# A change to a kernel

A Trainium2 kernel in raw Bass. Each change is traced through the code before it is run; then its result is given, and at the end why.

## The inputs

From the reference program:

~~~python
D_MODEL = 1024
BATCH = 1
SEQ = 128
DEPTH = 2
DEC_BATCH = 1
DEC_SEQ = 256
PAST_LEN = 128
GRID_W = 64
N_MIXERS = 2
N_A_LAYERS = (DEPTH + 1) // 2
N_B_LAYERS = DEPTH // 2
A_HEAD_DIM = 64
A_HEADS = D_MODEL // A_HEAD_DIM
A_KV_HEADS = 4
B_HEAD_DIM = 64
B_HEADS = D_MODEL // (2 * B_HEAD_DIM)
N_EXPERTS = 16
N_GROUPS = 4
EXPERTS_PER_GROUP = N_EXPERTS // N_GROUPS
TOP_K = 2
D_EXPERT = 512
N_MOD = 6
ROPE_THETA = 10000.0
Q_BLOCK = 128
EPS = 1e-6
kernel_name = 'hybrid_diffusion_gqa_diffattn_grouped_moe_step'
_drawn_inputs = setup_inputs
def setup_inputs(seed: int = 0) -> dict:
    key = jax.random.key(seed)
    ks = jax.random.split(key, 32)
    f32 = jnp.float32
    nrm = lambda k, shape, s: jax.random.normal(k, shape, f32) * s
    D = D_MODEL
    return {
        'x_prompt': nrm(ks[0], (BATCH, SEQ, D), 1.0),
        'x_sample': nrm(ks[1], (DEC_BATCH, DEC_SEQ, D), 1.0),
        'cache_k_a': nrm(ks[2], (DEC_BATCH, N_A_LAYERS, PAST_LEN, A_KV_HEADS, A_HEAD_DIM), 1.0),
        'cache_v_a': nrm(ks[3], (DEC_BATCH, N_A_LAYERS, PAST_LEN, A_KV_HEADS, A_HEAD_DIM), 1.0),
        'cache_k_b': nrm(ks[4], (DEC_BATCH, N_B_LAYERS, PAST_LEN, B_HEADS, 2, B_HEAD_DIM), 1.0),
        'cache_v_b': nrm(ks[5], (DEC_BATCH, N_B_LAYERS, PAST_LEN, B_HEADS, 2 * B_HEAD_DIM), 1.0),
        'c': nrm(ks[6], (DEC_BATCH, D), 1.0),
        'c_ctx': nrm(ks[7], (D,), 1.0),
        'w_mod': nrm(ks[8], (DEPTH, D, N_MOD * D), 0.5 * D ** -0.5),
        'b_mod': nrm(ks[9], (DEPTH, N_MOD * D), 0.02),
        'g_attn': 1.0 + nrm(ks[10], (DEPTH, D), 0.02),
        'g_ffn': 1.0 + nrm(ks[11], (DEPTH, D), 0.02),
        'w_qkv_a': nrm(ks[12], (N_A_LAYERS, D, (A_HEADS + 2 * A_KV_HEADS) * A_HEAD_DIM), D ** -0.5),
        'w_o_a': nrm(ks[13], (N_A_LAYERS, A_HEADS * A_HEAD_DIM, D), (A_HEADS * A_HEAD_DIM) ** -0.5),
        'g_q_a': 1.0 + nrm(ks[14], (N_A_LAYERS, A_HEAD_DIM), 0.02),
        'g_k_a': 1.0 + nrm(ks[15], (N_A_LAYERS, A_HEAD_DIM), 0.02),
        'w_qkv_b': nrm(ks[16], (N_B_LAYERS, D, 3 * D), D ** -0.5),
        'w_o_b': nrm(ks[17], (N_B_LAYERS, D, D), D ** -0.5),
        'lam_q1': nrm(ks[18], (N_B_LAYERS, B_HEAD_DIM), 0.1),
        'lam_k1': nrm(ks[19], (N_B_LAYERS, B_HEAD_DIM), 0.1),
        'lam_q2': nrm(ks[20], (N_B_LAYERS, B_HEAD_DIM), 0.1),
        'lam_k2': nrm(ks[21], (N_B_LAYERS, B_HEAD_DIM), 0.1),
        'g_sub_b': 1.0 + nrm(ks[22], (N_B_LAYERS, 2 * B_HEAD_DIM), 0.02),
        'w_router': nrm(ks[23], (D, N_EXPERTS), D ** -0.5),
        'b_router': nrm(ks[24], (N_EXPERTS,), 0.01),
        'w_gate': nrm(ks[25], (DEPTH, N_EXPERTS, D, D_EXPERT), D ** -0.5),
        'w_up': nrm(ks[26], (DEPTH, N_EXPERTS, D, D_EXPERT), D ** -0.5),
        'w_down': nrm(ks[27], (DEPTH, N_EXPERTS, D_EXPERT, D), D_EXPERT ** -0.5),
        'g_final': 1.0 + nrm(ks[28], (D,), 0.02),
    }
def setup_inputs(seed=0):
    import zlib
    import numpy as np
    out = dict(_drawn_inputs(seed))
    spreads = {}
    factors = {'g_attn': 2.943,
     'g_q_a': 8.0,
     'g_k_a': 3.014,
     'lam_q2': 2.893,
     'lam_k2': 2.685,
     'g_sub_b': 25.651,
     'g_final': 7.495,
     'cache_k_a': 8.0,
     'cache_v_a': 8.0,
     'cache_k_b': 8.0,
     'cache_v_b': 8.0}
    for name, (base, spread) in spreads.items():
        noise = np.random.default_rng([zlib.crc32(name.encode()), seed]).standard_normal(out[name].shape)
        drawn = base * np.exp(spread * noise) if base else spread * noise
        out[name] = __import__('jax').numpy.asarray(drawn.astype(out[name].dtype))
    for name, factor in factors.items():
        out[name] = (out[name] * factor).astype(out[name].dtype)
    return out
~~~

## The kernel

This version passes the check below. Parts that the changes do not touch are left out, as marked.

~~~python
from contextlib import ExitStack
import numpy as np
import concourse.bass as bass
from concourse import mybir
F32 = mybir.dt.float32
I32 = mybir.dt.int32
ALU = mybir.AluOpType
ACT = mybir.ActivationFunctionType
X = mybir.AxisListType.X
P = 128
D = 1024
NT = 3
KC = D // P
E = 16
NG = 4
GRID_W = 64
CAP = 64
XT = (2 * NT * P - 1) // CAP
TILES = E + XT
EPS = 1e-6
SLOT = 4096
NSLOT = 6
DEEP = 3
N_MOD = 6
# ... lines 25 to 31 stand in the diff
    c[:, C_UP:C_UP + P] = np.triu(np.ones((P, P)), 1)
    c[:, C_ONE:C_ONE + P] = 1.0
    inv = np.power(np.float32(10000.0), -np.arange(0, 32, 2, dtype=np.float32) / np.float32(32))
    for t in range(2):
        tok = np.arange(P) + P * t
        row = (tok // GRID_W).astype(np.float32)[:, None] * inv
        col = (tok % GRID_W).astype(np.float32)[:, None] * inv
        c[:, C_COS + 64 * t:C_COS + 64 * (t + 1)] = np.concatenate([np.cos(row)] * 2 + [np.cos(col)] * 2, 1)
        c[:, C_SIN + 64 * t:C_SIN + 64 * (t + 1)] = np.concatenate(
            [-np.sin(row), np.sin(row), -np.sin(col), np.sin(col)], 1)
    c[:, C_REVE:C_REVE + E] = E - np.arange(E)
# ... lines 43 to 48 stand in the diff
        def sb(name, shape, dt=F32):
            return ctx.enter_context(nc.sbuf_tensor(name, shape, dt))
        sems = {}
        def S(name):
            if name not in sems:
                sems[name] = ctx.enter_context(nc.semaphore(name))
            return sems[name]
        FIRST = dict(mod_ps=12, mod_sb=12, mod_stored=64, ld_cols=32, ld_gate_attn=32, ld_cache=32, xn_ready=3,
                     xn_turned=6, mod_bias=32, hT_dve=3, hT_act=3, qkv_done=9, qkv_copied=9, qk_ready=3, qk_turned=10, qkT_dve=5,
# ... lines 58 to 67 stand in the diff
        def at(name, l, n):
            if name.endswith("_more"):
# ... lines 70 to 75 stand in the diff
        gate_bc = sb("gate_bc", [P, 2, D])
        cf = sb("cf", [P, C_N])
        modsb = sb("modsb", [P, 12, P])
        cs = sb("cs", [P, KC, 32])
        cvec = sb("cvec", [P, 2, KC])
        gcol = sb("gcol", [P, 2, KC])
        colp = sb("colp", [P, 2, 2, KC])
        a1 = sb("a1", [P, 2, KC])
        wr = sb("wr", [P, KC, E])
        br = sb("br", [P, E])
        gqk = sb("gqk", [P, 2, 64])
        rope_qk = sb("rope_qk", [P, 2, 2, 2, 64])
        gsub = sb("gsub", [P, P])
        small = sb("small", [P, 16])
        ss = sb("ss", [P, 64])
        rs = sb("rs", [P, 64])
        nm = sb("nm", [P, 2, 2])
        sm = sb("sm", [P, 4, 2])
        rsm = sb("rsm", [P, 4, 2])
# ... lines 95 to 100 stand in the diff
        PS = ctx.enter_context(nc.psum_tensor("PS", [P, 8, 512], F32))
        ident = cf[:, C_ID:C_ID + P]
        upper = cf[:, C_UP:C_UP + P]
        ones = cf[:, C_ONE:C_ONE + P]
# ... lines 105 to 108 left out
        hT = r1.rearrange("p (k n) -> p k n", k=KC)
        qT = r1.rearrange("p (k n) -> p k n", k=KC)
# ... lines 111 to 113 left out
        oT = r3.rearrange("p (k n) -> p k n", k=KC)
        v = work[:, W_V:W_V + 4096].rearrange("p (t n) -> p t n", t=4)
        kc = gate_bc[:, 0, :]
        kT = work[:, W_KT:W_KT + 4096].rearrange("p (k n) -> p k n", k=KC)
# ... lines 118 to 126 left out
        hperm = r1.rearrange("p (t n) -> p t n", t=NT)
# ... lines 128 to 131 left out
        W_E, W_S = 3072, 3072 + 3 * SLOT
        xTp = gate_flat[:, 0:1024].rearrange("p (k n) -> p k n", k=KC)
        sg = gate_flat[:, 1024:1536].rearrange("p (b n) -> p b n", b=2)
        hE = gate_flat[:, 1536:2048].rearrange("p (b n) -> p b n", b=2)
        xTx = work[:, W_S:W_S + 512].rearrange("p (k n) -> p k n", k=KC)
        hTt = work[:, W_S + 512:W_S + 1024].rearrange("p (b c n) -> p b c n", b=2, c=2)
        ys = work[:, W_S + 1024:W_S + 2560].rearrange("p (b n) -> p b n", b=3)
        hotp = work[:, W_S + 2560:W_S + 2944].rearrange("p (t n) -> p t n", t=NT)
# ... lines 140 to 146 stand in the diff
        def plan():
            jobs, n = [], 0
            def add(kind, l, j):
                nonlocal n
                jobs.append((kind, l, j, n % NSLOT, n // NSLOT))
# ... lines 152 to 168 left out
        for kind, l, j, s, _u in jobs:
# ... lines 170 to 175 left out
        for n, (kind, l, j) in enumerate(jobs_b):
# ... lines 177 to 179 left out
        w_ready = [S(f"w_ready{s}") for s in range(3 * DEEP)]
# ... lines 181 to 188 left out
        def _(sp):
            freed = [None] * NSLOT
            def load(kind, l, j):
# ... lines 192 to 196 left out
                sp.dma_start(ring[:, s, :].rearrange("p (k n) -> p k n", k=KC), chunk_src(src, j)).then_inc(w_ready[s], 16)
            def expert(l, e, par, before):
                for m, w in enumerate((t_["w_gate"], t_["w_up"], t_["w_down"])):
                    src = w[l, bass.ds(e, 1)]
                    sp.wait_ge(*before(m))
                    if m < 2:
                        sp.dma_start(wE[par][:, m, :],
                                     src.rearrange("a (p k) n -> (a p) (k n)", k=KC)).then_inc(w_ready[3 * par + m], 16)
                    else:
                        sp.dma_start(wE[par][:, m, :].rearrange("p (q n) -> p q n", q=4),
                                     src.rearrange("a (q p) n -> p (a q) n", p=P)).then_inc(w_ready[3 * par + m], 16)
# ... lines 208 to 221 left out
            sp.dma_start(cvec[:, 0, :], t_["c_ctx"].rearrange("(p k) -> p k", k=KC)).then_inc(S("ld_c"), 16)
            sp.dma_start(cvec[:, 1, :], t_["c"][0].rearrange("(p k) -> p k", k=KC)).then_inc(S("ld_c"), 16)
            sp.dma_start(x[:, 0, :], t_["x_prompt"][0]).then_inc(S("ld_x"), 16)
            sp.dma_start(x[:, 1:3, :], t_["x_sample"][0].rearrange("(t p) n -> p t n", p=P)).then_inc(S("ld_x"), 16)
            sp.dma_start(cf[:], t_["consts"]).then_inc(S("ld_const"), 16)
# ... lines 227 to 233 left out
            sp.wait_ge(S("ld_y2"), 32)
# ... lines 235 to 238 left out
        def _(pool):
# ... lines 240 to 245 left out
            for l in range(2):
                pool.dma_start(gcol[:, l, :], t_["g_attn"][l].rearrange("(p k) -> p k", k=KC)).then_inc(S("ld_par"), 16)
# ... lines 248 to 252 left out
            pool.dma_start(wr[:], t_["w_router"].rearrange("(p k) e -> p k e", k=KC)).then_inc(S("ld_par"), 16)
            pool.dma_start(br[:], bc(t_["b_router"])).then_inc(S("ld_par"), 16)
            def mod_store(l, part):
# ... lines 256 to 258 left out
                for vec in range(2):
                    pool.dma_start(mod_d[l, vec].rearrange("(n g c) -> g n c", g=4, c=P)[:, lo:hi, :],
                                   modsb[vec:P:32, lo:hi, :], accum_op=ALU.add).then_inc(S("mod_stored"), 16)
            def mod_cols(l):
                pool.wait_ge(*at("mod_stored", l, 32 if l == 0 else 64))
                for vec in range(2):
                    pool.dma_start(colp[:, vec, :, :],
                                   mod_d[l, vec, 0:2 * D].rearrange("(m p k) -> p m k", m=2, k=KC)).then_inc(S("ld_cols"), 16)
            def row_bc(dst, l, vec, m, sem):
                pool.dma_start(dst, bc(mod_d[l, vec, m * D:(m + 1) * D])).then_inc(S(sem), 16)
# ... lines 269 to 281 left out
            def ffn_rows(l):
                pool.wait_ge(*at("o_done", l, 24))
                for vec in range(2):
                    row_bc(gate_bc[:, vec, :], l, vec, 2, "ld_gate_attn")
                pool.dma_start(gbc, bc(t_["g_ffn"][l])).then_inc(S("ld_rows"), 16)
# ... lines 287 to 299 stand in the diff
                    row_bc(gate_bc[:, vec, :], l, vec, 5, "ld_gate_ffn")
                pool.wait_ge(*at("rows_ready", l, 1))
                pool.wait_ge(*at("y_stored", l, 1))
                for t in range(NT):
                    for k in range(2):
                        pool.indirect_dma_start(yk[:, NT * k + t, :], None, y_d,
                                                bass.IndirectOffsetOnAxis(ap=rti[:, NT * k + t:NT * k + t + 1], axis=0)
                                                ).then_inc(S(f"ld_y{t}"), 16)
            mod_store(0, 0)
            mod_cols(0)
# ... lines 310 to 313 left out
            pool.dma_start(y_d[E * CAP:].rearrange("r n -> (r n)").rearrange("(p c n) -> p c n", p=P, n=512),
                           zero.unsqueeze(1).to_broadcast([P, XT, 512])).then_inc(S("y_cleared"), 16)
            mod_store(1, 0)
# ... lines 317 to 327 stand in the diff
                dst = t_["y_prompt"] if t == 0 else t_["y_sample"][P * (t - 1):P * t, :]
                pool.dma_start(dst, yk[:, t, :]).then_inc(S("y_out"), 16)
            pool.wait_ge(S("y_out"), 16 * NT)
# ... lines 331 to 341 left out
        QK_BANK = (1, 3, 5, 6)
# ... lines 343 to 353 left out
        def _(pe):
            def slot_ready(kind, l, j):
                s, u = place[(kind, l, j)]
                pe.wait_ge(w_ready[s], 16 * (u + 1))
                return s
            def mod_slot(l, j):
# ... lines 360 to 364 left out
                for k in range(KC):
                    for g in range(4):
                        mm = pe.matmul(PS[32 * g:32 * g + 32, 7, 0:P], cs[:, k, :],
                                       ring[:, s, 512 * k + P * g:512 * k + P * (g + 1)], start=(k == 0), stop=(k == KC - 1))
                mm.then_inc(S("mod_ps"), 1)
            def norm_transposes(l, t):
                pe.wait_ge(*at("xn_ready", l, t + 1))
                for half in range(2):
                    g = 2 * t + half
                    for c in range(4):
                        tr = pe.transpose(PS[:, g, P * c:P * (c + 1)], xn[:, t, 4 * half + c::KC], ident)
                    tr.then_inc(S("xn_turned"), 1)
            def project(l, kind, nslots, lhs, ready, then=None):
                for j in range(nslots):
                    s = slot_ready(kind, l, j)
                    for t in range(NT):
# ... lines 381 to 383 left out
                        else:
                            pe.wait_ge(*at(f"{kind}_copied", l, n - NT + 1))
                        for k in range(KC):
                            mm = pe.matmul(PS[:, 2 * t, :], lhs[:, k, P * t:P * (t + 1)], ring[:, s, 512 * k:512 * (k + 1)],
                                           start=(k == 0), stop=(k == KC - 1))
                        mm.then_inc(S(f"{kind}_done"), 1)
                        if then and j == nslots - 1 and t:
                            then(t - 1)
            def hT_ready(l):
                def f(t):
# ... lines 394 to 396 left out
                    pe.wait_ge(*at("hT_dve", l, t + 1))
                    pe.wait_ge(*at("hT_act", l, t + 1))
                return f
            def qk_transposes(l):
                pe.wait_ge(*at("ld_cache", l, 32))
                for n, (what, b, a, cnt) in enumerate(qk_groups(l)):
# ... lines 403 to 410 left out
                    for c in range(cnt):
# ... lines 412 to 416 left out
                        tr = pe.transpose(PS[:, QK_BANK[n % 4], P * c:P * (c + 1)], src, ident)
                    tr.then_inc(S("qk_turned"), 1)
            def scores(l, i):
# ... lines 420 to 428 left out
                for m in range(2):
                    mm = pe.matmul(PS[:, 2 * (i % 2) + m, 0:nk], qT[64 * m:64 * m + 64, pr, P * t:P * (t + 1)],
                                   kT[64 * m:64 * m + 64, pr // 4 if l == 0 else pr, kcols(t)], start=True, stop=True)
                mm.then_inc(S("s_done"), 1)
            def turn_p(l, i):
# ... lines 434 to 440 left out
                for m in range(2 if l == 0 else 1):
                    for c in range(len(blocks_of(t))):
                        tr = pe.transpose(PS[:, pT_bank(l, i, m), P * c:P * (c + 1)], pr_[:, i % 2, m, P * c:P * (c + 1)], ident)
                tr.then_inc(S("p_turned"), 1)
            def times_v(l, i):
# ... lines 446 to 452 left out
                for m in range(2 if l == 0 else 1):
                    for c, b in enumerate(bl):
# ... lines 455 to 459 left out
                        mm = pe.matmul(out, ptt[:, i % 2, m, P * c:P * (c + 1)], vals, start=(c == 0), stop=(c == len(bl) - 1))
                mm.then_inc(S("o_done"), 1)
# ... lines 462 to 472 left out
            def o_transposes(l):
                for g in range(6):
                    t, half = g // 2, g % 2
                    pe.wait_ge(*(at("o_copied", 0, 8 * (t + 1)) if l == 0 else (S("o_ready"), t + 1)))
                    for c in range(4):
                        tr = pe.transpose(PS[:, g, P * c:P * (c + 1)], q[:, t, 4 * half + c::KC], ident)
                    tr.then_inc(S("o_turned"), 1)
# ... lines 480 to 484 left out
            def logits(l, t):
                pe.wait_ge(*at("h_ready", l, t + 1))
                B = (1, 3) if t % 2 == 0 else (5, 7)
                if t == 2:
                    pe.wait_ge(*at("hr_dve", l, 1))
                    pe.wait_ge(*at("hr_act", l, 1))
                for half in range(2):
                    for c in range(4):
                        tr = pe.transpose(PS[:, B[half], P * c:P * (c + 1)],
                                          hperm[:, t, P * (4 * half + c):P * (4 * half + c + 1)], ident)
                    tr.then_inc(S("hr_turned"), 1)
                pe.wait_ge(*at("hr_dve", l, t + 1))
                pe.wait_ge(*at("hr_act", l, t + 1))
                for k in range(KC):
                    mm = pe.matmul(PS[:, 6, E * t:E * (t + 1)], hTr[:, t % 2, k // 4, P * (k % 4):P * (k % 4 + 1)], wr[:, k, :],
                                   start=(k == 0), stop=(k == KC - 1))
                mm.then_inc(S("logits"), 1)
            def ranks(l):
                pe.wait_ge(*at("oh_ready", l, 1))
                pe.matmul(PS[:, 2, 0:48], upper, R(0, 48), start=True, stop=True)
                pe.matmul(PS[:, 2, 64:112], ones, R(0, 48), start=True, stop=True).then_inc(S("ranks"), 1)
            def experts(l):
                base = moe_base[l]
                def tag(b):
                    return "more" if b else "main"
                def pick_pair(nth):
                    pe.wait_ge(*at("one_hot_main", l, nth))
                    for k in range(KC):
                        for t in range(NT):
# ... lines 514 to 538 stand in the diff
                def turn_h(b, nth):
                    pe.wait_ge(*at(f"h_{tag(b)}", l, nth))
# ... lines 541 to 551 stand in the diff
                                           hTt[:, b, f % 2, 64 * (f // 2):64 * (f // 2) + 64],
                                           w[:, 1024 * f + 512 * g:1024 * f + 512 * (g + 1)], start=(f == 0), stop=(f == 3))
                    mm.then_inc(tile_sem(f"down_{tag(b)}", l), 1)
                pick_pair(1)
# ... lines 556 to 588 stand in the diff
                    mod_slot(0, 1)
                    pe.wait_ge(S("ld_const"), 16)
                    for t in range(NT):
                        norm_transposes(0, t)
# ... lines 593 to 604 left out
                project(l, "wo", 2, oT, oT_ready(l), lambda t, l=l: logits(l, t))
                if l == 0:
                    pe.wait_ge(*at("hr_act", 0, 2))
# ... lines 608 to 616 left out
        def _(dve):
            chain = [0]
            def link(ins):
                chain[0] += 1
                ins.then_inc(S("dve_chain"), 1)
                dve.wait_ge(S("dve_chain"), chain[0])
            def done(ins, sem, n):
                sem = S(sem) if isinstance(sem, str) else sem
                ins.then_inc(sem, 1)
                dve.wait_ge(sem, n)
# ... lines 627 to 636 left out
            def cols(l):
                dve.wait_ge(*at("ld_cols", l, 32))
                dve.wait_ge(S("ld_par"), 16 * 11)
                for vec in range(2):
                    ins = dve.scalar_tensor_tensor(a1[:, vec, :], colp[:, vec, 1, :], 1.0, gcol[:, l, :], ALU.add, ALU.mult)
                ins.then_inc(S("a1_ready" if l == 0 else "a1_ready_b"), 1)
                dve.wait_ge(S("a1_ready" if l == 0 else "a1_ready_b"), 1)
            def hT_even(l, t):
# ... lines 645 to 649 left out
                ins.then_inc(S("hT_dve"), 1)
            def rope_tables():
                link(dve.tensor_scalar(gqk[:, 0, :], gqk[:, 0, :], 0.125, None, ALU.mult))
                for w in range(2):
                    for t in range(2):
# ... lines 655 to 659 left out
                        for f in range(2):
                            ins = dve.tensor_tensor(o4[:, :, f, :], s4[:, :, f, :], g4[:, :, 1 - f, :], ALU.mult)
# ... lines 662 to 664 left out
            def rope(dst, nh, cos, sin, end=link):
# ... lines 666 to 670 left out
                for rc in range(2):
                    for f in range(2):
                        sn = sin[:, 32 * rc + 16 * f:32 * rc + 16 * f + 16]
                        ins = dve.tensor_tensor(t5[:, rc::2, f, :], s5[:, rc::2, 1 - f, :],
# ... lines 675 to 750 left out
            def sub_norm(t):
                dve.wait_ge(S("o_squared"), 8 * (t + 1))
                rstd(8, 1.0 / P, 8 * t)
                for h in range(8):
                    ins = dve.scalar_tensor_tensor(q[:, t, P * h:P * (h + 1)], q[:, t, P * h:P * (h + 1)],
# ... lines 756 to 776 left out
            def attn_to_ffn(l):
                dve.wait_ge(*at("ld_gate_attn", l, 32))
                for j in range(2):
                    if j == 1:
                        dve.wait_ge(*at("ld_rows", l, 80))
                        for vec in range(2):
                            ins = dve.scalar_tensor_tensor(sbc[:, vec, 1, :], sbc[:, vec, 1, :], 1.0, gbc, ALU.add, ALU.mult)
                        link(ins)
                    for t in range(NT):
                        n = NT * j + t
                        dve.wait_ge(*at("wo_done", l, n + 1))
                        done(dve.tensor_tensor(tmp2[:, 0:512], PS[:, 2 * t, :], gate_bc[:, min(t, 1), 512 * j:512 * (j + 1)],
                                               ALU.mult), *at("wo_copied", l, n + 1))
                        done(dve.tensor_tensor(x[:, t, 512 * j:512 * (j + 1)], x[:, t, 512 * j:512 * (j + 1)], tmp2[:, 0:512],
# ... lines 791 to 793 left out
            def norm_ffn(l, t):
                dve.wait_ge(*at("sq_ffn", l, t + 1))
                rstd(1, 1.0 / D, t)
                vec = min(t, 1)
                out = hperm[:, t, :].rearrange("p (k a) -> p a k", k=KC)
                link(dve.scalar_tensor_tensor(tmp1[:], x[:, t, :], rs[:, t:t + 1], sbc[:, vec, 1, :], ALU.mult, ALU.mult))
                done(dve.tensor_tensor(out, tmp1.rearrange("p (a k) -> p a k", k=KC),
                                       sbc[:, vec, 0, :].rearrange("p (a k) -> p a k", k=KC), ALU.add), *at("h_ready", l, t + 1))
                dve.wait_ge(*at("hr_turned", l, 2 * t + 1))
                if t == 2:
                    dve.wait_ge(*at("logits", l, 1))
                dve.tensor_copy(hTr[:, t % 2, 0, :], PS[:, 1 if t % 2 == 0 else 5, :]).then_inc(S("hr_dve"), 1)
            def one_hot(out, ranks):
# ... lines 807 to 816 stand in the diff
                sg_, m_ = R(48, 48), R(96, 48)
                p6 = R(144, 72).rearrange("p (g c) -> p g c", g=12)
                t3 = lambda ap, n: ap.rearrange("p (t e) -> p t e", t=n)
                oh1, oh2 = R(216, 48), R(264, 48)
                cand = R(312, 48)
                tot = R(640, 48)
# ... lines 823 to 830 left out
                dve.tensor_tensor(t3(sg_, 3), t3(PS[:, 6, 0:48], 3), br[:].unsqueeze(1).to_broadcast([P, 3, E]),
                                  ALU.add).then_inc(S("lg_ready"), 1)
                dve.wait_ge(*at("sig_ready", l, 1))
# ... lines 834 to 843 left out
                link(dve.tensor_tensor(t3(ing, 3), t3(t0, 3), gm.unsqueeze(2).to_broadcast([P, 3, NG]), ALU.is_equal))
                dve.tensor_scalar(t0, ing, 4.0, -4.0, ALU.mult, ALU.add)
                link(dve.tensor_tensor(t3(m_, 12), s4, ing.unsqueeze(2).to_broadcast([P, 12, 4]), ALU.mult))
                link(dve.tensor_tensor(t3(m_, 12), t3(m_, 12), t0.unsqueeze(2).to_broadcast([P, 12, 4]), ALU.add))
                for k, o in enumerate((oh1, oh2)):
                    vk, ck = vv[:, 3 * k:3 * k + 3], cc[:, 3 * k:3 * k + 3]
                    link(dve.tensor_reduce(vk, t3(m_, 3), X, ALU.max))
                    link(dve.tensor_tensor(t3(cand, 3), t3(m_, 3), vk.unsqueeze(2).to_broadcast([P, 3, E]), ALU.is_equal))
                    link(dve.tensor_tensor(t3(cand, 3), t3(cand, 3),
                                           cf[:, C_REVE:C_REVE + E].unsqueeze(1).to_broadcast([P, 3, E]), ALU.mult))
                    link(dve.tensor_reduce(ck, t3(cand, 3), X, ALU.max))
                    link(dve.tensor_tensor(t3(o, 3), t3(cand, 3), ck.unsqueeze(2).to_broadcast([P, 3, E]), ALU.is_equal))
                    if k == 0:
                        link(dve.scalar_tensor_tensor(m_, o, -8.0, m_, ALU.mult, ALU.add))
                dve.tensor_tensor(oh, oh1, oh2, ALU.add).then_inc(S("oh_ready"), 1)
                dve.wait_ge(*at("ranks", l, 1))
                dve.tensor_copy(rk, PS[:, 2, 0:48])
                link(dve.tensor_copy(tot, PS[:, 2, 64:112]))
                dve.tensor_tensor(rk[:, 16:32], rk[:, 16:32], tot[:, 0:16], ALU.add)
                link(dve.tensor_tensor(c1, tot[:, 0:16], tot[:, 16:32], ALU.add))
# ... lines 864 to 870 stand in the diff
                c16 = cmp_.rearrange("p (e c) -> p e c", e=E)
                link(dve.tensor_tensor(c16, cnt.unsqueeze(2).to_broadcast([P, E, 5]),
                                       thr.unsqueeze(1).to_broadcast([P, E, 5]), ALU.is_gt))
                link(dve.tensor_reduce(pref[:, 16:32], c16, X, ALU.add))
                dve.tensor_copy(nxi[:], pref[:, 16:32]).then_inc(S("nx_ready"), 1)
            def rows(l):
                oh = R(0, 48)
                t3 = lambda ap, n: ap.rearrange("p (t e) -> p t e", t=n)
# ... lines 879 to 884 left out
                thr = cf[:, C_THR:C_THR + 5]
# ... lines 886 to 894 left out
                dve.wait_ge(*at("nx_ready", l, 1))
# ... lines 896 to 905 left out
                link(dve.scalar_tensor_tensor(tl, jj, float(E - 1), bs, ALU.add, ALU.add))
# ... lines 907 to 910 left out
                link(dve.scalar_tensor_tensor(rr, jj, -float(CAP), rr, ALU.mult, ALU.add))
                link(dve.scalar_tensor_tensor(tl, tl, float(CAP), rr, ALU.mult, ALU.add))
                dve.tensor_copy(rti[:], tl).then_inc(S("rows_ready"), 1)
            def experts(l):
# ... lines 915 to 918 left out
                def tag(b):
                    return "more" if b else "main"
                def take_pair(nth):
# ... lines 922 to 930 stand in the diff
                                      ALU.mult).then_inc(tile_sem(f"h_{tag(b)}", l), 1)
                def take_hT(b, nth):
# ... lines 933 to 943 stand in the diff
                            dve.wait_ge(tile_sem("rank_more", l), dve.snap(seen))
                            dve.tensor_scalar(rkx[:], rkx[:], -float(CAP), None, ALU.add).then_inc(tile_sem("rank_more", l), 1)
                            dve.reg_add(seen, seen, 1)
                            dve.wait_ge(tile_sem("rank_more", l), dve.snap(seen))
                            one_hot(hotx.unsqueeze(1), rkx[:].unsqueeze(1)).then_inc(tile_sem("one_hot_more", l), 1)
                            take_further(reg + 1)
                            gated(1, reg + 1)
                            take_hT(1, reg + 1)
                            dve.reg_add(more, more, 1)
                        dve.nop()
# ... lines 954 to 975 stand in the diff
                                              yk[:, t, :], ALU.mult, ALU.add))
                link(dve.tensor_tensor(yk[:, t, :], yk[:, t, :], gate_bc[:, min(t, 1), :], ALU.mult))
                done(dve.tensor_tensor(x[:, t, :], x[:, t, :], yk[:, t, :], ALU.add), *at("x_moe", l, t + 1))
            def last_norm(t):
                dve.wait_ge(S("sq_final"), t + 1)
                rstd(1, 1.0 / D, t)
                dve.scalar_tensor_tensor(yk[:, t, :], x[:, t, :], rs[:, t:t + 1], gfin,
# ... lines 983 to 991 left out
            lam0 = 0.8 - 0.6 * float(np.exp(-0.3))
# ... lines 993 to 1031 left out
        def _(act):
# ... lines 1033 to 1035 left out
            def scale_y(l, t):
                act.wait_ge(*at(f"ld_y{t}", l, 32))
                act.activation(yk[:, t, :], yk[:, t, :], ACT.Identity, scale=small[:, 8 + t:9 + t]).then_inc(S("y_scaled"), 1)
# ... lines 1039 to 1043 left out
            def take_mod(l, j):
# ... lines 1045 to 1047 left out
                act.copy(modsb[:, j, :], PS[:, 7, 0:P]).then_inc(S("mod_sb"), 1)
            def hT_odd(l):
                act.wait_ge(S("a1_ready" if l == 0 else "a1_ready_b"), 1)
                for g in range(1, 6, 2):
# ... lines 1052 to 1057 left out
                    ins.then_inc(S("hT_act"), 1)
# ... lines 1059 to 1138 left out
            def route(l):
                for t in range(NT):
# ... lines 1141 to 1147 left out
                    if t == 2:
                        act.wait_ge(*at("logits", l, 1))
                    act.copy(hTr[:, t % 2, 1, :], PS[:, 3 if t % 2 == 0 else 7, :]).then_inc(S("hr_act"), 1)
                act.wait_ge(*at("lg_ready", l, 1))
                act.activation(R(48, 48), R(48, 48), ACT.Sigmoid).then_inc(S("sig_ready"), 1)
            def experts(l):
                act.wait_ge(*at("nx_ready", l, 1))
# ... lines 1155 to 1157 left out
                HALVES = 32
                act.copy(ss[0:1, 20:21], cf[0:1, 0:1]).then_inc(S("y_main"), 1)
                act.copy(ss[0:1, 21:22], cf[0:1, 0:1]).then_inc(tile_sem("y_more", l), 1)
                act.copy(ss[0:1, 22:23], cf[0:1, 0:1]).then_inc(tile_sem("y_stored_more", l), HALVES)
                def tag(b):
                    return "more" if b else "main"
                def silu(b, nth):
                    act.wait_ge(*at(f"gu_{tag(b)}", l, nth))
                    act.activation(sg[:, b, :], PS[:, 4 * b + 1, 0:256], ACT.Silu).then_inc(tile_sem(f"silu_{tag(b)}", l), 1)
                y_rows = y_d.rearrange("(c s) (g n) -> c g s n", s=CAP, g=2)
                def take_y(b, buf, nth, c, sem):
# ... lines 1169 to 1179 stand in the diff
                            silu(1, reg + 1)
                            act.wait_ge(tile_sem("y_stored_more", l), reg * HALVES + HALVES)
                            take_y(1, 2, reg + 1, reg + E, tile_sem("y_stored_more", l))
                            act.reg_add(more, more, 1)
# ... lines 1184 to 1203 stand in the diff
                    act.wait_ge(*at(f"y_stored{par}", l, HALVES * E // 2))
                act.wait_ge(tile_sem("y_stored_more", l), act.snap(more) * HALVES + HALVES)
                act.copy(ss[0:1, 23:24], cf[0:1, 0:1]).then_inc(S("y_stored"), 1)
# ... lines 1207 to 1268 left out
~~~

## The check

Each version is built for the chip and then run in the instruction-level simulator with its race detector on. The run must end, and the outputs must be finite and agree with the reference within bounds. A version can fail by a data race, a semaphore race, a deadlock, NaN or inf, wrong values, a read of memory that it has not written, or a refusal by the build. The simulator fills memory that was never written with NaN and refuses most reads of bytes that still belong to an earlier tile.

## Change 1, to the kernel above

~~~diff
--- before.py
+++ after.py
@@ -25,7 +25,8 @@
 C_ID, C_UP, C_ONE = 0, 128, 256
 C_COS, C_SIN = 384, 512
 C_REVE, C_REVG, C_THR, C_IOTA = 640, 656, 660, 665
-C_N = C_IOTA + CAP
+C_TOK = C_IOTA + CAP
+C_N = C_TOK + NT
 def shape_constants():
     c = np.zeros((P, C_N), np.float32)
     c[:, C_ID:C_ID + P] = np.eye(P)
@@ -43,6 +44,7 @@
     c[:, C_REVG:C_REVG + NG] = NG - np.arange(NG)
     c[:, C_THR:C_THR + 5] = CAP * np.arange(1, 6)
     c[:, C_IOTA:C_IOTA + CAP] = np.arange(CAP)
+    c[:, C_TOK:C_TOK + NT] = np.arange(P)[:, None] + P * np.arange(NT)
     return c
 def hybrid_step_kernel(nc, t_):
     with ExitStack() as ctx:
@@ -58,10 +60,11 @@
                      qkT_act=5, state_out=32, s_done=24, nm_ready=24, p_ready=24, p_turned=24, pT_act=24, pT_dve=24,
                      o_done=24, o_copied=24, o_ready=3, o_turned=6, oT_dve=3, oT_act=3, wo_done=6, wo_copied=6, x_attn=6,
                      sq_attn=3, sq_ffn=3, ld_rows=80, ld_gate_ffn=32, h_ready=3, hr_turned=6, hr_dve=3,
-                     hr_act=3, logits=3, lg_ready=1, sig_ready=1, oh_ready=1, ranks=1, nx_ready=1, rows_ready=1,
+                     hr_act=3, logits=3, lg_ready=1, sig_ready=1, oh_ready=1, ranks=1, nx_ready=1, ranks_ready=1, rows_ready=1,
                      x_moe=3, y_main=E + 1, y_stored=1, y_stored0=16 * E, y_stored1=16 * E, ld_y0=32, ld_y1=32,
-                     ld_y2=32, y_scaled=3)
-        FIRST |= {f"{x}_main": E // 2 for x in ("rank", "one_hot", "x_picked", "xT")}
+                     ld_y2=32, y_scaled=3, h_stored=48, idx_main=E // 2 - 1, idx_ready=E // 2 - 1,
+                     x_rows=16 * (E // 2 - 1))
+        FIRST |= {f"{x}_main": E // 2 for x in ("one_hot", "x_picked", "xT")}
         FIRST |= {f"{x}_main": E for x in ("gu", "silu", "h", "h_turned", "hT", "down")}
         def tile_sem(name, l):
             return S(f"{name}{l}") if name.endswith("_more") else S(name)
@@ -70,6 +73,7 @@
                 return tile_sem(name, l), n
             return S(name), n + (FIRST[name] if l == 1 else 0)
         mod_d = nc.dram_tensor("mod_scratch", [2, 2, N_MOD * D], F32, kind="Internal").ap()
+        h_d = nc.dram_tensor("h_scratch", [NT * P, D], F32, kind="Internal").ap()
         y_d = nc.dram_tensor("y_scratch", [TILES * CAP, D], F32, kind="Internal").ap()
         ring = sb("ring", [P, NSLOT, SLOT])
         x = sb("x", [P, NT, D])
@@ -95,6 +99,7 @@
         work = sb("work", [P, 19456])
         rti = sb("rti", [P, 6], I32)
         nxi = sb("nxi", [P, E], I32)
+        idxi = sb("idxi", [P, E // 2], I32)
         rkm = sb("rkm", [P, E * NT])
         rkp = sb("rkp", [P, 2 * NT])
         rkx = sb("rkx", [P, NT])
@@ -140,7 +145,9 @@
         hotx = work[:, W_S + 2944:W_S + 3136].rearrange("p (t n) -> p t n", t=NT)
         wE = [ring[:, 0:3, :], ring[:, 3:6, :], work[:, W_E:W_S].rearrange("p (m n) -> p m n", m=3)]
         yk = work[:, 0:6144].rearrange("p (j n) -> p j n", j=6)
-        gfin = modsb[:].rearrange("p a b -> p (a b)")[:, 0:D]
+        gfin = ring[:, 3, 0:D]
+        xrow = modsb[:].rearrange("p a b -> p (a b)")[:, 0:D]
+        xro = modsb[:].rearrange("p a b -> p (a b)")[:, D:D + 512]
         rt = work[:, W_S + 3136:W_S + 4096]
         def R(a, n):
             return rt[:, a:a + n]
@@ -287,13 +294,29 @@
                 for vec in range(2):
                     row_bc(sbc[:, vec, 0, :], l, vec, 3, "ld_rows")
                     row_bc(sbc[:, vec, 1, :], l, vec, 4, "ld_rows")
+            def store_h(l):
+                for t in range(NT):
+                    pool.wait_ge(*at("h_ready", l, t + 1))
+                    pool.dma_start(h_d[P * t:P * (t + 1), :], hperm[:, t, :]).then_inc(S("h_stored"), 16)
+            def gather_x(l, pair):
+                pool.wait_ge(*at("idx_ready", l, pair))
+                pool.wait_ge(*at("x_picked_main", l, pair))
+                pool.indirect_dma_start(xrow, None, h_d,
+                                        bass.IndirectOffsetOnAxis(ap=idxi[:, pair:pair + 1], axis=0)
+                                        ).then_inc(S("x_rows"), 16)
             def moe_dmas(l):
                 if l == 0:
                     mod_store(1, 1)
-                    pool.wait_ge(*at("hT_act", 0, 3))
-                    pool.wait_ge(*at("hT_dve", 0, 3))
-                    mod_cols(1)
                     pool.wait_ge(S("mod_stored"), 128)
+                pool.wait_ge(*at("h_stored", l, 48))
+                for pair in range(1, E // 2):
+                    gather_x(l, pair)
+                    if l == 0 and pair == 1:
+                        pool.wait_ge(*at("hT_act", 0, 3))
+                        pool.wait_ge(*at("hT_dve", 0, 3))
+                        mod_cols(1)
+                if l == 1:
+                    pool.wait_ge(*at("gu_main", 1, E - 2))
                     pool.dma_start(gfin, bc(t_["g_final"])).then_inc(S("ld_gf"), 16)
                 pool.wait_ge(*at("hT_main", l, E))
                 for vec in range(2):
@@ -317,11 +340,13 @@
             pool.wait_ge(*at("mod_stored", 0, 64))
             pool.wait_ge(S("y_cleared"), 16)
             ffn_rows(0)
+            store_h(0)
             moe_dmas(0)
             pool.wait_ge(*at("x_moe", 0, 3))
             cache(1)
             states(1)
             ffn_rows(1)
+            store_h(1)
             moe_dmas(1)
             for t in range(NT):
                 pool.wait_ge(S("y_ready"), t + 1)
@@ -514,25 +539,42 @@
                             mm = pe.matmul(PS[:, 0 if k < 4 else 6, P * (k % 4):P * (k % 4 + 1)], hperm[:, t, P * k:P * (k + 1)],
                                            hotp[:, t, :], start=(t == 0), stop=(t == NT - 1))
                     mm.then_inc(S("x_picked_main"), 1)
+                def index_pair(pair):
+                    pe.wait_ge(*at("one_hot_main", l, pair + 1))
+                    pe.wait_ge(*at("xT_main", l, pair))
+                    for t in range(NT):
+                        mm = pe.matmul(PS[:, 6, 0:1], hotp[:, t, :], cf[:, C_TOK + t:C_TOK + t + 1],
+                                       start=(t == 0), stop=(t == NT - 1))
+                    mm.then_inc(S("idx_main"), 1)
+                def turn_pair(pair):
+                    pe.wait_ge(*at("idx_ready", l, pair))
+                    pe.wait_ge(*at("x_rows", l, 16 * pair))
+                    for k in range(KC):
+                        tr = pe.transpose(PS[:, 0 if k < 4 else 6, P * (k % 4):P * (k % 4 + 1)], xrow[:, P * k:P * (k + 1)], ident)
+                    tr.then_inc(S("x_picked_main"), 1)
                 def pick_further(nth):
                     pe.wait_ge(*at("one_hot_more", l, nth))
-                    for k in range(KC):
-                        for t in range(NT):
-                            mm = pe.matmul(PS[:, 4, CAP * k:CAP * (k + 1)], hperm[:, t, P * k:P * (k + 1)], hotx[:, t, :],
+                    for t in range(NT):
+                        for g in range(2):
+                            mm = pe.matmul(PS[CAP * g:CAP * (g + 1), 4, :], hotx[:, t, :], hperm[:, t, 512 * g:512 * (g + 1)],
                                            start=(t == 0), stop=(t == NT - 1))
                     mm.then_inc(tile_sem("x_picked_more", l), 1)
-                def weights(m, i, r):
-                    s = 3 * (r % DEEP) + m
-                    pe.wait_ge(w_ready[s], 16 * (base[s] + 2 * i + r // DEEP + 1))
-                def gate_up(b, i, r, nth):
-                    pe.wait_ge(*(at("xT_more", l, nth) if b else at("xT_main", l, 3 * i + r // 2 + 1)))
-                    weights(0, i, r)
-                    weights(1, i, r)
-                    w = wE[r % DEEP]
+                    pe.wait_ge(*at("x_row_more", l, nth))
+                    for c in range(4):
+                        tr = pe.transpose(PS[:, 4, P * c:P * (c + 1)], xro[:, P * c:P * (c + 1)], ident)
+                    tr.then_inc(tile_sem("x_turned_more", l), 1)
+                def weights(m, e):
+                    s = 3 * (e % DEEP) + m
+                    pe.wait_ge(w_ready[s], 16 * (base[s] + e // DEEP + 1))
+                def gate_up(b, e, nth):
+                    pe.wait_ge(*(at("xT_more", l, nth) if b else at("xT_main", l, e // 2 + 1)))
+                    weights(0, e)
+                    weights(1, e)
+                    w = wE[e % DEEP]
                     for k in range(KC):
                         for g in range(2):
                             mm = pe.matmul(PS[64 * g:64 * g + 64, 4 * b + 1, :],
-                                           xTx[:, k, :] if b else xTp[:, k, CAP * (r % 2):CAP * (r % 2 + 1)],
+                                           xTx[:, k, :] if b else xTp[:, k, CAP * (e % 2):CAP * (e % 2 + 1)],
                                            w[:, 0:2, 512 * k + 256 * g:512 * k + 256 * (g + 1)],
                                            start=(k == 0), stop=(k == KC - 1))
                     mm.then_inc(tile_sem(f"gu_{tag(b)}", l), 1)
@@ -541,11 +583,11 @@
                     for c in range(2):
                         tr = pe.transpose(PS[:, 4 if b else 2, P * c:P * (c + 1)], hE[:, b, P * c:P * (c + 1)], ident)
                     tr.then_inc(tile_sem(f"h_turned_{tag(b)}", l), 1)
-                def down(b, i, r, nth):
-                    weights(2, i, r)
+                def down(b, e, nth):
+                    weights(2, e)
                     pe.wait_ge(*at(f"hT_{tag(b)}", l, nth))
                     pe.wait_ge(*at(f"y_{tag(b)}", l, nth))
-                    w = wE[r % DEEP][:, 2, :]
+                    w = wE[e % DEEP][:, 2, :]
                     for f in range(4):
                         for g in range(2):
                             mm = pe.matmul(PS[64 * g:64 * g + 64, 4 * b + 3, :],
@@ -556,33 +598,28 @@
                 pe.wait_ge(*at("nx_ready", l, 1))
                 more = pe.alloc_register(f"pe_more{l}")
                 pe.reg_mov(more, 0)
-                def expert(i, r):
-                    e = 6 * i + r
-                    nx = pe.value_load(nxi[0:1, bass.ds(e, 1)], min_val=0, max_val=5)
+                for e in range(E):
+                    nx = pe.value_load(nxi[0:1, e:e + 1], min_val=0, max_val=5)
                     with pe.If(nx > 0):
                         with pe.Fori(0, nx):
                             pe.reg_add(more, more, 1)
                             nth = pe.snap(more)
                             pick_further(nth)
-                            gate_up(1, i, r, nth)
+                            gate_up(1, e, nth)
                             turn_h(1, nth)
-                            down(1, i, r, nth)
+                            down(1, e, nth)
                         pe.nop()
                     with pe.Else():
                         pe.nop()
-                    gate_up(0, i, r, e + 1)
-                    if r % 2 and not (isinstance(e, int) and e == E - 1):
-                        pick_pair(3 * i + (r + 3) // 2)
-                    if not (isinstance(e, int) and e == 0):
-                        down(0, i, r - 1, e)
+                    gate_up(0, e, e + 1)
+                    if e % 2 == 0 and e < E - 2:
+                        index_pair(e // 2 + 1)
+                    if e:
+                        down(0, e - 1, e)
+                    if e % 2 and e < E - 1:
+                        turn_pair((e + 1) // 2)
                     turn_h(0, e + 1)
-                expert(0, 0)
-                with pe.Fori(0, (E - 1) // 6) as i:
-                    for r in range(1, 7):
-                        expert(i, r)
-                for r in range(1 + 6 * ((E - 1) // 6), E):
-                    expert(0, r)
-                down(0, 0, E - 1, E)
+                down(0, E - 1, E)
             for l in range(2):
                 if l == 0:
                     mod_slot(0, 0)
@@ -807,10 +844,8 @@
                 return dve.tensor_tensor(out, cf[:, C_IOTA:C_IOTA + CAP].unsqueeze(1).unsqueeze(1).to_broadcast(out.shape),
                                          ranks.unsqueeze(3).to_broadcast(out.shape), ALU.is_equal)
             def hot_pair(l, i):
-                dve.tensor_copy(rkp[:], rkm[:, bass.ds(2 * NT * i, 2 * NT)]).then_inc(S("rank_main"), 1)
-                dve.wait_ge(*at("rank_main", l, i + 1))
                 one_hot(hotp.rearrange("p t (e n) -> p e t n", e=2),
-                        rkp[:].rearrange("p (e t) -> p e t", e=2)).then_inc(S("one_hot_main"), 1)
+                        rkm[:, 2 * NT * i:2 * NT * (i + 1)].rearrange("p (e t) -> p e t", e=2)).then_inc(S("one_hot_main"), 1)
             def route(l):
                 dve.wait_ge(*at("logits", l, NT))
                 oh = R(0, 48)
@@ -864,7 +899,8 @@
                 dve.tensor_tensor(rk[:, 32:48], rk[:, 32:48], c1, ALU.add)
                 link(dve.tensor_tensor(cnt, c1, tot[:, 32:48], ALU.add))
                 link(dve.scalar_tensor_tensor(tot, rk, 1.0, oh, ALU.add, ALU.mult))
-                link(dve.tensor_scalar(rkm[:].rearrange("p (e t) -> p t e", t=NT), t3(tot, 3), -1.0, None, ALU.add))
+                done(dve.tensor_scalar(rkm[:].rearrange("p (e t) -> p t e", t=NT), t3(tot, 3), -1.0, None, ALU.add),
+                     *at("ranks_ready", l, 1))
                 hot_pair(l, 0)
                 dve.memset(pref, 0.0)
                 thr = cf[:, C_THR:C_THR + 5]
@@ -922,9 +958,15 @@
                     dve.wait_ge(*at("x_picked_main", l, nth))
                     dve.tensor_copy(xTp[:, 0:4, :], PS[:, 0, :].rearrange("p (k n) -> p k n", k=4))
                     dve.tensor_copy(xTp[:, 4:8, :], PS[:, 6, :].rearrange("p (k n) -> p k n", k=4)).then_inc(S("xT_main"), 1)
+                def take_index(pair):
+                    dve.wait_ge(*at("idx_main", l, pair))
+                    dve.tensor_copy(idxi[:, pair:pair + 1], PS[:, 6, 0:1]).then_inc(S("idx_ready"), 1)
                 def take_further(nth):
                     dve.wait_ge(*at("x_picked_more", l, nth))
-                    dve.tensor_copy(xTx, PS[:, 4, :].rearrange("p (k n) -> p k n", k=KC)).then_inc(tile_sem("xT_more", l), 1)
+                    dve.tensor_copy(xro, PS[:, 4, :]).then_inc(tile_sem("x_row_more", l), 1)
+                    dve.wait_ge(*at("x_turned_more", l, nth))
+                    dve.tensor_copy(xTx.rearrange("p (g c) n -> p c g n", g=2),
+                                    PS[:, 4, :].rearrange("p (c g n) -> p c g n", c=4, g=2)).then_inc(tile_sem("xT_more", l), 1)
                 def gated(b, nth):
                     dve.wait_ge(*at(f"silu_{tag(b)}", l, nth))
                     dve.tensor_tensor(hE[:, b, :], sg[:, b, :], PS[:, 4 * b + 1, 256:512],
@@ -933,11 +975,10 @@
                     dve.wait_ge(*at(f"h_turned_{tag(b)}", l, nth))
                     dve.tensor_copy(hTt[:, b],
                                     PS[:, 4 if b else 2, 0:256].rearrange("p (c n) -> p c n", c=2)).then_inc(tile_sem(f"hT_{tag(b)}", l), 1)
-                def expert(i, par, left=2):
-                    e = 2 * i + par
-                    nx = dve.value_load(nxi[0:1, bass.ds(e, 1)], min_val=0, max_val=5)
+                def expert(e):
+                    nx = dve.value_load(nxi[0:1, e:e + 1], min_val=0, max_val=5)
                     with dve.If(nx > 0):
-                        dve.tensor_copy(rkx[:], rkm[:, bass.ds(NT * e, NT)]).then_inc(tile_sem("rank_more", l), 1)
+                        dve.tensor_copy(rkx[:], rkm[:, NT * e:NT * (e + 1)]).then_inc(tile_sem("rank_more", l), 1)
                         dve.reg_add(seen, seen, 1)
                         with dve.Fori(0, nx):
                             reg = dve.snap(more)
@@ -954,22 +995,21 @@
                     with dve.Else():
                         dve.nop()
                     gated(0, e + 1)
-                    if par and left >= 1:
-                        take_pair(i + 2)
-                    if par and left >= 2:
-                        hot_pair(l, i + 2)
+                    pair = e // 2 + 1
+                    if pair < E // 2:
+                        if e % 2 == 0:
+                            take_index(pair)
+                            if pair + 1 < E // 2:
+                                hot_pair(l, pair + 1)
+                        else:
+                            take_pair(pair + 1)
                     take_hT(0, e + 1)
                 take_pair(1)
                 hot_pair(l, 1)
-                expert(0, 0)
+                expert(0)
                 rows(l)
-                expert(0, 1)
-                with dve.Fori(1, E // 2 - 2) as i:
-                    expert(i, 0)
-                    expert(i, 1)
-                for i in (E // 2 - 2, E // 2 - 1):
-                    expert(i, 0, E // 2 - 1 - i)
-                    expert(i, 1, E // 2 - 1 - i)
+                for e in range(1, E):
+                    expert(e)
             def combine(l, t):
                 dve.wait_ge(*at("y_scaled", l, t + 1))
                 link(dve.scalar_tensor_tensor(yk[:, t, :], yk[:, NT + t, :], small[:, 11 + t:12 + t],
@@ -1169,11 +1209,12 @@
                     act.wait_ge(*at(f"down_{tag(b)}", l, nth))
                     act.activation(ys[:, buf, :], PS[:, 4 * b + 3, :], ACT.Copy).then_inc(tile_sem(f"y_{tag(b)}", l), 1)
                     act.wait_ge(*at(f"y_{tag(b)}", l, nth + 1))
+                    rows = y_rows[c:c + 1] if isinstance(c, int) else y_rows[bass.ds(c, 1)]
                     for g in range(2):
-                        act.dma_start(y_rows[bass.ds(c, 1), g].rearrange("a s n -> (a s) n"),
+                        act.dma_start(rows[:, g].rearrange("a s n -> (a s) n"),
                                       ys[CAP * g:CAP * (g + 1), buf, :]).then_inc(sem, 16)
                 def further(e):
-                    nx = act.value_load(nxi[0:1, bass.ds(e, 1)], min_val=0, max_val=5)
+                    nx = act.value_load(nxi[0:1, e:e + 1], min_val=0, max_val=5)
                     with act.If(nx > 0):
                         with act.Fori(0, nx):
                             reg = act.snap(more)
@@ -1184,20 +1225,16 @@
                         act.nop()
                     with act.Else():
                         act.nop()
-                def expert(e, par, before=None):
+                def expert(e):
                     further(e)
                     silu(0, e + 1)
-                    if before is not None:
-                        act.wait_ge(*at(f"y_stored{1 - par}", l, HALVES * before))
-                    take_y(0, 1 - par, e, e - 1, S(f"y_stored{1 - par}"))
+                    if e > 2:
+                        act.wait_ge(*at(f"y_stored{1 - e % 2}", l, HALVES * ((e - 1) // 2)))
+                    take_y(0, 1 - e % 2, e, e - 1, S(f"y_stored{1 - e % 2}"))
                 further(0)
                 silu(0, 1)
-                expert(1, 1)
-                expert(2, 0)
-                expert(3, 1, 1)
-                with act.Fori(2, E // 2) as i:
-                    expert(2 * i, 0, i - 1)
-                    expert(2 * i + 1, 1, i)
+                for e in range(1, E):
+                    expert(e)
                 act.wait_ge(*at("y_stored1", l, HALVES * (E // 2 - 1)))
                 take_y(0, 1, E, E - 1, S("y_stored1"))
                 for par in range(2):
~~~

### Trace

1. Hunks in order.
- Constants: `C_TOK` adds NT columns to `cf`, holding token numbers p+128t.
- FIRST: adds ranks_ready, h_stored=48, idx_main and idx_ready=7, x_rows=112; drops rank_main.
- Memory: DRAM `h_d`; SBUF `idxi`; `gfin` moves to `ring[:, 3, 0:D]`; `xrow` and `xro` alias `modsb`.
- Pool: `store_h`, `gather_x`, reordered `moe_dmas`.
- PE: `index_pair`, `turn_pair` (banks 0, 6); new `pick_further` (bank 4); the expert loop is unrolled.
- DVE: `hot_pair` reads `rkm` directly; `take_index`; two-step `take_further`; unrolled loop.
- ACT: unrolled, with a static slice for `y_rows`.

2. Space. Per partition in bytes: ring 98304, work 77824, x 12288, gate_bc 8192, modsb 6144, cf 732·4=2928, cs 1024: 206704. The printed small tensors from cvec to rsm add 4624; rti, nxi, rkm, rkp and rkx add 316; idxi adds 32. Total 211676. The Trainium skill's SBUF page gives 224−16 = about 208 KiB usable, so it fits by about 1,200 bytes before padding.

3. Index values. `hotp[:, t, :]` is [128 tokens, 128 slots] and the moving operand is [128,1]. The output `PS[:, 6, 0:1]` is the sum over t of onehot·token, at most 383 and exact. An empty slot gives 0, so it gathers token 0 instead of zeros. Its row stays finite and no token's rank names it. The DVE copy to I32 resembles the printed `rti` conversion. `h_d` has 384 rows, so every index is in bounds.

4. Layout of main x. The old pick used `hperm[:, t, P*k:P*(k+1)]`. `store_h` writes hperm rows unchanged, and `turn_pair` transposes `xrow[:, P*k:...]` into the same columns of banks 0 and 6. `take_pair` is unchanged. Equal.

5. Does bank 6 collide? `index_pair(p)` waits xT_main p, so DVE has read the previous pair. `turn_pair(p)` waits idx_ready p, so the index has been read. `take_pair(p+1)` waits x_picked_main p+1. The next `index_pair(p+1)` waits xT_main p+1. Every handover is waited.

6. Counts. one_hot_main: `hot_pair` 0 and 1, then 2..7 at e=0,2,..,10, making 8. Index pairs 1..7 run at e=0..12, making 7. x_picked is 1+7=8 and xT_main is 1+7=8. x_rows is 7·16=112. All match FIRST for layer 1. ranks_ready is 1 per layer.

7. Does the loop lock? At e=0 PE issues gate_up(0), then index_pair(1), needing one_hot 2 (`hot_pair(l,1)` precedes DVE `expert(0)`) and xT_main 1. DVE passes gated(1), take_index(1), hot_pair(2), take_hT(1). At e=1 PE does index nothing, down(0) needs hT 1, and turn_pair(1) needs x_rows 16. Pool needs idx_ready 1 and x_picked 1, both met. DVE after gated(2) waits x_picked 2 and then writes xTp; gated(2) follows silu 2 and gu 2, so PE has finished with the old xTp. In the middle, e=6: index_pair(4) needs xT_main 4, given at DVE e=5. Last: at e=13 turn_pair(7), at e=14 no index, at e=15 nothing. No cycle.

8. hotp reuse: `hot_pair(pair+1)` follows take_index(pair), whose idx_main proves the PE reads are over. Removing `rkp` loses the rank_main wait, and `done(... ranks_ready)` now orders the rkm write before `hot_pair(l, 0)`.

9. xrow and h_d. gather p waits x_picked_main p, which means turn_pair(p-1), or for p=1 the first pick. h_stored 48 is waited before gathers, all three stores complete. Layer 1's stores follow x_moe, downstream of all layer 0 gathers and turns. Before the first gather, `mod_stored` 128 is waited, so modsb's stores have finished. hperm's later overwrite also follows x_rows through PE. Closed by these waits.

10. Pool progress in layer 0: `store_h` waits h_ready, which depends on rows already issued. `mod_cols(1)` after pair 1 still waits hT_act and hT_dve 3. Its colp users come in layer 1.

11. gfin lies in slot 3, which is wE[1] gate weights: experts 1,4,7,10,13. The wait gu_main(1, 14) covers expert 13's main gate_up, and its further tiles precede it on PE. No later expert uses slot 3.

12. pick_further: output `PS[64g+s, 4, n]` = x[s, 512g+n]. The g groups lie on different quadrants, so each start clears its own bits. The transposes give column 128c+64g+n for k=4g+c, and the two rearranges agree. Bank 4: x_row_more orders the read before the transposes, and xT_more before gate_up and turn_h. xro is reused only after x_turned_more.

13. Who last read xro's bytes? xro is modsb blocks 8..11. `mod_store(1, 1)` reads `modsb[vec:P:32, lo:hi, :]`; the lo and hi lines are left out. For layer 0 and e≥2, DVE has passed take_pair(2) → x_picked 2 → x_rows 16 → Pool after mod_stored 128. For e=0 or 1, DVE's `tensor_copy(xro, ...)` waits only x_picked_more, which comes from one_hot_more. No printed wait there reaches mod_stored 128. So does a further tile of expert 0 or 1 run in layer 0? Only if nxi>0, meaning over 64 of the 768 assignments, against a mean of 48. The data decide this; it is possible, not certain. In time, the mod store is likely issued during routing, before the many linked DVE ops and the first further pick end, but time is not an order. This stays open.

14. Weights: base + e//3 + 1 equals the old 2i + r//3 for e=6i+r. ACT: e=3 waits y_stored0 32, e=4 y_stored1 32, e=5 y_stored0 64; the old values match. `rows[:, g]` keeps the shape. rkx still takes rkm columns 3e..3e+2.

15. Weighing. Main-path layouts, counts and bank handovers close. The riskiest access is the early write of xro over modsb (step 13), unordered only for experts 0 and 1 in layer 0 and executed only on overflow. The main path's xrow write is closed by `pool.wait_ge(S("mod_stored"), 128)`. A pass is the likelier forecast, with a data race as the alternative.

Verdict before the run: it passes the check (chance of passing: 71 in 100).

### Result

The version failed with a data race.

~~~text
RaceCondition: Single-core race (core 0)
READ(nxi) without proper synchronization with prior op WRITE(nxi) which is DVE instruction #253, but this READ is only synchronized with DVE instructions through #252.
Prior Instruction I-6876 : DVE TensorCopy wait:S[dve_chain]>=58 out=[dt.int32@nxi_set:[[16, 128], [1, 16]]] in=[dt.float32@work_set+19002:[[19456, 128], [1, 16]]]  update:S[nx_ready]++1
Current Instruction I-6884 : DVE TensorLoad out=[R[DVE_tmp_load_nxi_6883]] in=[dt.int32@nxi_set:[[16, 1], [1, 1]]] 
~~~

## Trying a fix

The message says that DVE's own `TensorLoad` of `nxi` is ordered only behind DVE instruction #252, while the `TensorCopy` that writes `nxi` is #253. That copy ends `route` and increments `nx_ready`; the load is the `value_load` in DVE's `expert(0)`. DVE's next waits, `x_picked_main` 1 in `take_pair(1)` and none in `hot_pair(l, 1)`, do not prove #253 complete: PE produces that count from `one_hot_main`, which precedes #253. Before the change, `hot_pair(l, 1)` copied into `rkp` after #253 and waited for `rank_main` 2, which covered #253 as well. Dropping that copy and wait exposed the load; the wait in `rows(l)` comes after `expert(0)`. The repair has to supply `nx_ready` before the first load, once per layer, which also covers later loads. Step 13's open overlap is mended too: `xro` may be written before `mod_stored` 128.

~~~diff
--- before.py
+++ after.py
@@ -1007,4 +1007,7 @@
                 take_pair(1)
                 hot_pair(l, 1)
+                dve.wait_ge(*at("nx_ready", l, 1))
+                if l == 0:
+                    dve.wait_ge(S("mod_stored"), 128)
                 expert(0)
                 rows(l)
~~~

`nx_ready` comes from an earlier DVE copy, so its wait cannot lock and orders every `nxi` load on DVE. `mod_stored` ends at 128, so that wait leaves no later increment uncounted. Pool reaches its last mod store after `h_ready` 3, already given; the left-out mod slots likely all precede the experts. The remaining risk is a second fault in the gathers or further tiles that the early stop hid, or another order that `rank_main` supplied. Chance of passing: 77 in 100.

The patched version passed the check.

The pass confirms that the `nx_ready` wait cures the reported race; the patched version was not run on a chip. The `mod_stored` wait was never tested alone and adds more order than that race needed. It answers step 13, but it holds DVE in layer 0 even without overflow; `take_further` is a narrower place. That it cannot lock rests partly on left-out mod slots.

## Why change 1 failed

What decides the case is the race detector's rule: a read needs a wait or an explicit drain that proves the earlier write complete, even when both are on one engine. The Trainium skill's VectorE page likewise says that a same-engine read-after-write needs a semaphore. The deleted wait in `hot_pair(l, 1)` gave that proof by accident. The page also says that one intervening DVE op removed the staleness it measured, and several stand here. Those measurements had DVE ops as readers, though, and the reader here is a register load, so harm on a chip is unclear.

The trace in hindsight. Step 8 went wrong: "Removing `rkp` loses the rank_main wait, and `done(... ranks_ready)` now orders the rkm write before `hot_pair(l, 0)`." It assumed that the wait served only `rkp` and `rkm`, and looked at one call, where `link` had already ordered the write of `rkm`. Walking DVE's printed lines from `.then_inc(S("nx_ready"), 1)` to `expert(0)` would have shown no wait that covers this copy. No step examined how the reads of `nxi` are ordered, and step 15 therefore put the greatest risk at `xro` and wrongly forecast a pass.

Step 13 left open the write of `xro` over `modsb` for experts 0 and 1 in layer 0. The patched version closes it with the wait for `mod_stored` 128. The message does not concern that pair, and whether the overflow path ran is not shown, so no run proves that the wait was needed.

To carry over. When a same-engine semaphore wait is removed together with its buffer, list every earlier write on that engine that the wait also covered at each call, and find the wait that now stands before each later read, register loads included.
